# A change to a kernel

A Trainium2 kernel in Tile for eight cores. Each change is traced through the code before it is run; then its result is given, and at the end why.

## The inputs

From the reference program:

~~~python
D_MODEL = 1024
BATCH = 1
SEQ = 1024
DEPTH = 1
HEAD_DIM = 64
ROT_DIM = HEAD_DIM // 4
ROPE_THETA = 500000.0
NSA_HEADS = 8
NSA_KV_GROUPS = 2
NSA_HPG = NSA_HEADS // NSA_KV_GROUPS
CMP_BLOCK = 32
CMP_STRIDE = 16
CMP_HIDDEN = 256
SLC_BLOCK = 64
SLC_TOPK = 16
WINDOW = 512
NSA_QBLOCK = 64
FORCED_SCORE = 1e4
HGRN_HEADS = 4
HGRN_DK = 64
HGRN_DV = 64
HGRN_CHUNK = 64
MEM_HEADS = 4
MEM_TOKENS = 256
NSA_WIDTH = NSA_HEADS * HEAD_DIM
NSA_KV_WIDTH = NSA_KV_GROUPS * HEAD_DIM
HGRN_WIDTH = HGRN_HEADS * HGRN_DK
MEM_WIDTH = MEM_HEADS * HEAD_DIM
MIX_WIDTH = NSA_WIDTH + HGRN_WIDTH + MEM_WIDTH
IN_SIZES = (NSA_WIDTH, NSA_KV_WIDTH, NSA_KV_WIDTH, NSA_KV_WIDTH, NSA_KV_WIDTH, NSA_KV_WIDTH, NSA_KV_WIDTH,
            3 * NSA_HEADS, HGRN_WIDTH, HGRN_WIDTH, HGRN_WIDTH, HGRN_WIDTH, MEM_WIDTH)
IN_WIDTH = sum(IN_SIZES)
D_FF = 2816
EPS = 1e-6
MASK_VALUE = -1e30
kernel_name = "hybrid_nsa_hgrn2_memory_macaron"
~~~

The reference program's inputs, by name, type and shape, before any split over the cores:

~~~text
x: bfloat16 [1, 1024, 1024]
mem: bfloat16 [1, 256, 1024]
ffn1_norm: bfloat16 [1, 1024]
ffn1_w_gate: bfloat16 [1, 1024, 2816]
ffn1_w_up: bfloat16 [1, 1024, 2816]
ffn1_w_down: bfloat16 [1, 2816, 1024]
mix_norm: bfloat16 [1, 1024]
w_in: bfloat16 [1, 1024, 2584]
w_out: bfloat16 [1, 1024, 1024]
nsa_q_norm: bfloat16 [1, 64]
nsa_k_norm: bfloat16 [1, 64]
cmp_pos_k: bfloat16 [1, 32, 64]
cmp_w1_k: bfloat16 [1, 2048, 256]
cmp_w2_k: bfloat16 [1, 256, 64]
cmp_pos_v: bfloat16 [1, 32, 64]
cmp_w1_v: bfloat16 [1, 2048, 256]
cmp_w2_v: bfloat16 [1, 256, 64]
nsa_out_norm: bfloat16 [1, 512]
hgrn_lb_logits: bfloat16 [2, 256]
hgrn_out_norm: bfloat16 [1, 256]
mem_norm: bfloat16 [1, 1024]
mem_w_k: bfloat16 [1, 1024, 256]
mem_w_v: bfloat16 [1, 1024, 256]
mem_q_norm: bfloat16 [1, 64]
mem_k_norm: bfloat16 [1, 64]
mem_out_norm: bfloat16 [1, 256]
ffn2_norm: bfloat16 [1, 1024]
ffn2_w_gate: bfloat16 [1, 1024, 2816]
ffn2_w_up: bfloat16 [1, 1024, 2816]
ffn2_w_down: bfloat16 [1, 2816, 1024]
~~~

## The kernel

This version passes the check below. Parts that the changes do not touch are left out, as marked.

~~~python
from contextlib import ExitStack
import numpy as np
import ml_dtypes
import concourse.bass as bass
from concourse import mybir
F32 = mybir.dt.float32
F16 = mybir.dt.float16
BF16 = mybir.dt.bfloat16
U16 = mybir.dt.uint16
ACT = mybir.ActivationFunctionType
ALU = mybir.AluOpType
AX = mybir.AxisListType
# ... lines 13 to 20 left out
C_T, C_S, PW2 = 0, 128, 388
# ... lines 22 to 28 left out
def _consts():
# ... lines 30 to 34 left out
    id16 = np.eye(128, dtype=np.float16)
# ... lines 36 to 66 left out
    fix = np.concatenate([_u16(id16), _u16(masks), hm, _u16(d16)], axis=1)
# ... lines 68 to 74 left out
def _body(tc, nc, ins, outs, es):
# ... lines 76 to 82 left out
    V, S, G, T = nc.vector, nc.scalar, nc.gpsimd, nc.tensor
# ... lines 84 to 94 left out
    id16 = fix[:, 0:128].bitcast(F16)
# ... lines 96 to 139 left out
    zwm = cp.tile([128, 512], F16, name="zer")
    zer = zwm[:, 0:260]
# ... lines 142 to 146 left out
    def rstd_of(dst, ss, n):
        S.activation(dst, ss, ACT.Ln, bias=epsb[:dst.shape[0], 0:1], scale=1.0 / n)
        S.activation(dst, dst, ACT.Exp, scale=-0.5)
# ... lines 150 to 152 left out
    def sumsq_v(dst, src, n):
        junk = a2.tile([128, D], BF16, name="junkv", tag="sq", bufs=1)
        V.tensor_tensor_reduce(out=junk[:, :n], in0=src, in1=src, scale=1.0, scalar=0.0, op0=ALU.mult, op1=ALU.add, accum_out=dst)
# ... lines 156 to 158 left out
    def x_stat(hf):
# ... lines 160 to 163 left out
        for t in range(4):
            V.tensor_scalar(dgx[:, 4 * hf + t, :], id16, ssx[hf][:, t:t + 1], None, ALU.mult)
    def x_T(hf):
        sl = slice(4 * hf, 4 * hf + 4)
        for k in range(8):
# ... lines 169 to 173 left out
            else:
                S.activation(hTa[:, k, sl, :], pt[:], ACT.Copy, scale=gains[:, k:k + 1])
    FT = [(0, 128), (128, 128), (256, 96)]
    aT1 = ep.tile([128, 3, 8, 128], F16, name="aT1")
    def up_mm(hf, fi):
        sl = slice(4 * hf, 4 * hf + 4)
# ... lines 180 to 185 left out
    def up_act(hf, fi, pg, pu):
        sl = slice(4 * hf, 4 * hf + 4)
# ... lines 188 to 229 left out
    w1, w2, pos = {}, {}, {}
    for a in "kv":
        w1[a] = chunk()[:].rearrange("p a b -> p (a b)").rearrange("p (k f) -> p k f", f=256)
        nc.sync.dma_start(out=w1[a], in_=ins["cmp_w1_" + a][0].rearrange("(k p) f -> p k f", p=128))
# ... lines 234 to 239 left out
    for t in (ksa, kwa):
        G.memset(t[64:128].rearrange("p a b c -> p (a b c)"), 0.0)
        G.memset(t[64:68].rearrange("p a b c -> p (a b c)"), 1.0)
# ... lines 243 to 249 left out
    for t in (qA, qS, qW):
        G.memset(t[64:128].rearrange("p a b -> p (a b)"), 0.0)
        G.memset(t[96:97].rearrange("p a b -> p (a b)"), BIG)
    vm = op.tile([128, 2, 4, 65], F16, name="vm")
    G.memset(vm[:, :, :, 64:65], 1.0)
    def scaled_T(src, r, mul, gcol, dst, ks, evac=("V", "A")):
        dg = a2.tile([128, 128], F16, name="dg")
        V.tensor_scalar(dg[:], id16, r, mul, ALU.mult, ALU.mult)
        plain_T(src, dg[:], gcol, dst, ks, evac)
    def plain_T(src, dg, gcol, dst, ks, evac=("V", "A")):
        ks = list(ks)
        for i in range(0, len(ks), 4):
# ... lines 262 to 266 left out
            if evac[(i // 4) % len(evac)] == "V":
                V.tensor_tensor(dst[:, kk[0]:kk[0] + n, :], pt[:, :n, :], gains[:, gcol + kk[0]:gcol + kk[0] + n].unsqueeze(2).to_broadcast([128, n, 128]), ALU.mult)
            else:
                for j, k in enumerate(kk):
                    S.activation(dst[:, k, :], pt[:, j, :], ACT.Copy, scale=gains[:, gcol + k:gcol + k + 1])
# ... lines 272 to 276 left out
    def rope_to(dst, src, nh):
        t = a2.tile([128, 2, 8, 16], F32, name="ropet")
        bc = lambda a: a.unsqueeze(1).to_broadcast([128, nh, a.shape[1]])
# ... lines 280 to 282 left out
        V.tensor_tensor(dst[:, :, 0:16], t[:, 0, :nh, :], t[:, 1, :nh, :], ALU.add)
# ... lines 284 to 291 left out
    def head_fin(sq):
        n = sq.shape[1]
        ss = a2.tile([128, 8], F32, name="hss", bufs=4)
        V.tensor_reduce(ss[:, :n], sq, AX.X, ALU.add)
        rstd_of(ss[:, :n], ss[:, :n], 64)
        return ss[:, :n]
    def hg(j, n):
        return hgain[:, j:j + 1, :].to_broadcast([128, n, 64])
    def bch(r, n):
        return r.unsqueeze(2).to_broadcast([128, n, 64])
    def sigmoid(dst, src):
        S.activation(dst, src, ACT.Relu, bias=c80[:, 0:1])
        S.activation(dst, dst, ACT.Exp, bias=c80[:, 0:1], scale=-1.0)
        S.activation(dst, dst, ACT.Ln, bias=one1[:, 0:1])
        S.activation(dst, dst, ACT.Exp, scale=-1.0)
    def sig_steps(pairs):
        for i in range(4):
            for dst, src in pairs:
                if i == 0:
                    S.activation(dst, src, ACT.Relu, bias=c80[:, 0:1])
                elif i == 1:
                    S.activation(dst, dst, ACT.Exp, bias=c80[:, 0:1], scale=-1.0)
                elif i == 2:
                    S.activation(dst, dst, ACT.Ln, bias=one1[:, 0:1])
                else:
                    S.activation(dst, dst, ACT.Exp, scale=-1.0)
# ... lines 318 to 333 left out
    def down(c0, w):
        pt = piece(part, c0, w)
        m = 512 // w
        for t in range(0, 8, m):
            po = bank([128, m, w])
            for j in range(m):
                for fi, (f0, fw) in enumerate(FT):
                    T.matmul(po[:, j, :], aT1[:fw, fi, t + j, :], wd[:fw, fi, c0:c0 + w], start=fi == 0, stop=fi == 2)
            evac(pt[:, t:t + m, :], po[:])
# ... lines 343 to 347 left out
    def x1_piece(i, c0, w):
        acc = bank([128, 512])
        rc = piece(rcv, c0, w)
        for r in range(8):
            T.matmul(acc[:, :w], id16, rc[:, r, :], start=r == 0, stop=r == 7)
        cs = slice(c0, c0 + w)
        V.scalar_tensor_tensor(x1[:, cs], acc[:, :w], 0.5 / ASC, xo[:, cs], ALU.mult, ALU.add)
        sumsq(ss1[:, i:i + 1], x1[:, cs], w)
        V.tensor_scalar(x1s[:, cs], x1[:, cs], ASC, None, ALU.mult)
    kmT = op.tile([64, 4, 256], F16, name="kmT")
    ssm = op.tile([128, 2], F32, name="ssm")
    for t in range(2):
        sumsq(ssm[:, t:t + 1], memx[:, t, :], D)
    rstd_of(ssm[:], ssm[:], D)
    down(*PIECES[0])
    for t in range(2):
        scaled_T(memx[:, t, :], ssm[:, t:t + 1], 1.0, 24, memh[:, :, t * 128:(t + 1) * 128], range(8))
    down(*PIECES[1])
    down(*PIECES[2])
    def mem_mm(t):
        pk = bank([128, 2, 4, 64])
        for c, wt in enumerate((w_mk, w_mv)):
            for k in range(8):
                T.matmul(pk[:, c].rearrange("p a b -> p (a b)"), memh[:, k, t * 128:(t + 1) * 128], wt[:, k, :], start=k == 0, stop=k == 7)
        return pk
    def mem_post(t, pk):
        sq = head_sq([pk[:, 0]])
        S.copy(vm[:, t, :, 0:64], pk[:, 1])
        kmf = a2.tile([128, 4, 64], F32, name="kmf")
        V.tensor_tensor(kmf[:], pk[:, 0], hg(3, 4), ALU.mult)
        rm = head_fin(sq)
        kmn = a2.tile([128, 4, 64], F16, name="kmn")
        V.tensor_tensor(kmn[:], kmf[:], bch(rm, 4), ALU.mult)
        return kmn
    def mem_T(t, kmn):
        ptm = bank([64, 4, 128], F16)
        for h in range(4):
            T.transpose(ptm[:, h, :], kmn[:, h, :], id16)
        S.copy(kmT[:, :, t * 128:(t + 1) * 128], ptm[:])
    lbt = op.tile([128, 4], F32, name="lbt")
    V.tensor_tensor(lbt[:, 0:2], gains[:, 40:42], gains[:, 42:44], ALU.subtract)
    sigmoid(lbt[:, 0:2], lbt[:, 0:2])
    V.tensor_scalar(lbt[:, 2:4], lbt[:, 0:2], -1.0, 1.0, ALU.mult, ALU.add)
# ... lines 391 to 397 stand in the diff
    x1_piece(0, *PIECES[0])
    pk1 = mem_mm(1)
    x1_piece(1, *PIECES[1])
    x1_piece(2, *PIECES[2])
    es1.close()
    es2 = ExitStack()
    ap = es2.enter_context(tc.sbuf_pool(name="act", bufs=1, reuse_waits="tile"))
    def sum_rstd(ss, n, d):
        r = a2.tile([128, 1], F32, name="r1")
        V.tensor_reduce(r[:], ss[:, 0:n], AX.X, ALU.add)
        rstd_of(r[:], r[:], d)
        return r
    hT = ap.tile([128, 8, 128], F16, name="hT", tag="hT")
    r1 = sum_rstd(ss1, 3, D)
    mem_T(0, kmn0)
    warm(6)
    scaled_T(x1s, r1[:, 0:1], 1.0 / ASC, 8, hT, range(8))
    LAT, LATP = 0.14, 0.2
    ENG = {"V": V, "S": S, "G": G}
    steps, tl = [], {}
    s2bufs = 7
    CAP = {"bank": 8, "s2": s2bufs, "P": 6}
    def newtile(key, pool):
        if pool == "bank":
            tl[key] = bank([128, 512])
        elif pool == "P":
            tl[key] = a2.tile([128, 4, 128], F16, name="P", tag="P", bufs=CAP["P"])
        else:
            tl[key] = ap.tile([128, 512], F32, name="s2", tag="s2", bufs=s2bufs)
    def op_(eng, dur, fn, r="", w="", al="", lat=0.0, pri=0.0):
        durs = dict(zip(eng, dur)) if isinstance(dur, tuple) else {eng: dur}
        al = [tuple(a.split(":")) if ":" in a else (a, "bank") for a in al.split()]
        steps.append(dict(durs=durs, fn=fn, r=r.split(), w=w.split(), al=al, lat=lat, pri=pri))
    def run_steps(pre):
        n = len(steps)
        deps = [dict() for _ in range(n)]
# ... lines 434 to 468 left out
        for i in range(n - 1, -1, -1):
            rank[i] = mind[i] + steps[i]["lat"] + max([0.0] + [rank[j] + LAT for j in succ[i]])
# ... lines 471 to 479 left out
        while left_n:
# ... lines 481 to 516 left out
            done[i], eng_of[i] = st + d + steps[i]["lat"], e
# ... lines 518 to 527 left out
        for st, i, e, gap in order:
# ... lines 529 to 531 left out
            if e == "T" and gap > 0.6 and s["al"] and s["al"][0][1] == "bank":
                warm(min(8, int((gap - 0.1) / 0.27)), tl[s["al"][0][0]])
            s["fn"](ENG.get(e))
        return max(t for t in done)
    def cpy(e, dst, src):
        if e is S:
            S.copy(dst, src)
        else:
            e.tensor_copy(dst, src)
    def vw(key, h=None, parts=slice(0, 128), n=512, dt=F32):
        t = tl[key][parts]
        if len(t.shape) == 3:
            t = t.rearrange("p a b -> p (a b)")
        if dt != F32:
            t = t.bitcast(dt)
        t = t[:, :n]
        return t if h is None else t.rearrange("p (h d) -> p h d", h=h)
    def small(name, w):
        return ap.tile([128, w], F32, name=name)
    def step_proj(key, wt, w, dur):
        def f(e):
            for k in range(8):
                T.matmul(tl[key][:, :w], hT[:, k, :], wt[:, k, :w], start=k == 0, stop=k == 7)
# ... lines 555 to 562 left out
    G.memset(vpay[:, :, 64:65], 1.0)
    G.memset(ev1r[:, 0:4, :], 0)
# ... lines 565 to 567 left out
    rk = small("rk", 4)
# ... lines 569 to 571 left out
    kv3 = lambda: vw("kv", 8)
    kw3 = lambda: vw("kw", 4, n=256)
    step_proj("kv", w_kv, 512, 2.15)
    op_("S", .2, lambda e: S.activation(vw("sqk", 8)[:, 0:2, :], kv3()[:, 4:6, :], ACT.Square), r="kv", w="sqk", al="sqk:s2")
    op_("V", .2, lambda e: V.tensor_tensor(kn[:, :, 0, :], kv3()[:, 4:6, :], hg(1, 2), ALU.mult), r="kv", w="kn0")
    step_proj("kw", w_kw, 280, 1.2)
    op_("S", .2, lambda e: S.activation(vw("sqk", 8)[:, 2:4, :], kw3()[:, 0:2, :], ACT.Square), r="kw sqk", w="sqk1")
    op_("V", .2, lambda e: V.tensor_tensor(kn[:, :, 1, :], kw3()[:, 0:2, :], hg(1, 2), ALU.mult), r="kw", w="kn1")
    op_("V", .34, lambda e: V.tensor_reduce(rk[:], vw("sqk", 8)[:, 0:4, :], AX.X, ALU.add), r="sqk sqk1", w="rk")
# ... lines 581 to 583 left out
    op_("V", .34, lambda e: V.tensor_tensor(kr[:], kn[:], rk[:].rearrange("p (b g) -> p g b", b=2).unsqueeze(3).to_broadcast([128, 2, 2, 64]), ALU.mult), r="kn rk kn0 kn1", w="kr")
    def f_ptk(e):
        for g in range(2):
            T.transpose(vw("ptk", 2, n=256, dt=F16)[:, g, :], kr[:, g].rearrange("p b d -> p (b d)"), id16)
    op_("T", .14, f_ptk, r="kr", w="ptk", al="ptk")
    op_("V", .2, lambda e: V.tensor_copy(kpay, vw("ptk", 2, n=256, dt=F16)), r="ptk", w="kpay")
    op_("SV", (.16, .2), lambda e: cpy(e, vpay[:, 0:2, 0:64], kv3()[:, 6:8, :]), r="kv", w="vp0")
    op_("SV", (.16, .2), lambda e: cpy(e, vpay[:, 2:4, 0:64], kw3()[:, 2:4, :]), r="kw", w="vp1")
    def f_ag1(e):
        with tc.collective(replica_groups=GROUPS, shared_outs=[ev1r[:, 4:12, :]], sems=1) as cc:
            (recv,) = cc.sems
            inc = cc.remote_dma_broadcast_einops(ev1r[:, 4:12, :], pay1r[:], remote_sem=recv, repeat="R p f -> S p R f")
            cc.wait_inc(recv, inc, acquire=[ev1r[:, 4:12, :]])
    op_("G", .2, f_ag1, r="kpay vp0 vp1", w="ev1", lat=3.7)
    op_("V", .14, lambda e: V.tensor_copy(ksa[0:64, :, 0, :], kpay[0:64]), r="kpay", w="ksao")
    op_("V", .14, lambda e: V.tensor_copy(kwa[0:64, :, 0, :], kpay[64:128]), r="kpay", w="kwao")
    qn_ = lambda: vw("qn", 8)
    rq = small("rq", 8)
    qr = ap.tile([128, 8, 64], F16, name="qr")
    qa3 = lambda: vw("qa", 8)
    step_proj("qa", w_qa, 512, 2.15)
    op_("S", .48, lambda e: S.activation(vw("sqq"), vw("qa"), ACT.Square), r="qa", w="sqq", al="sqq:s2")
    op_("V", .6, lambda e: V.tensor_tensor(qn_(), qa3(), hg(0, 8), ALU.mult), r="qa", w="qn", al="qn:s2")
    op_("V", .6, lambda e: V.tensor_reduce(rq[:], vw("sqq", 8), AX.X, ALU.add), r="sqq", w="rq")
    step_rstd(rq[:], "rq", 64)
    op_("V", .75, lambda e: rope_to(qn_(), qn_(), 8), r="qn", w="qn")
    op_("V", .6, lambda e: V.tensor_tensor(qr[:], qn_(), bch(rq[:], 8), ALU.mult), r="qn rq", w="qr")
    def f_ptq(e):
        for h in range(8):
            T.transpose(vw("ptq", 8, slice(0, 64), 1024, F16)[:, h, :], qr[:, h, :], id16)
    op_("T", .55, f_ptq, r="qr", w="ptq", al="ptq")
    for g in range(2):
        hs = slice(4 * g, 4 * g + 4)
        op_("SV", (.48, .34), lambda e, hs=hs: cpy(e, qA[0:64, hs, :], vw("ptq", 8, slice(0, 64), 1024, F16)[:, hs, :]), r="ptq", w="qA%d" % g)
    for g in range(2):
        hs = slice(4 * g, 4 * g + 4)
        op_("GV", (.55, .2), lambda e, hs=hs: cpy(e, qS[0:64, hs], qA[0:64, hs]), r="qA%d" % g, w="qS%d" % g)
# ... lines 621 to 627 stand in the diff
    def f_ptc(e):
# ... lines 629 to 654 stand in the diff
    qh = ap.tile([128, 2, 128], F32, name="qh")
    E = ap.tile([128, 7, 256], F32, name="E", tag="E")
    Z = ap.tile([128, 7, 256], BF16, name="Z", tag="Z")
    vh = ap.tile([128, 4, 64], F16, name="vh")
    gh = ap.tile([128, 256], F32, name="gh")
    keT = ap.tile([128, 2, 128], BF16, name="keT")
    q2 = qh[:].rearrange("p a t -> p (a t)")
    k2 = kh[:].rearrange("p a t -> p (a t)")
    b = E[:, 5, :]
    def f_qf(e):
        for j in range(4):
            for k in range(8):
                T.matmul(vw("qf", 4)[:, j, :], w_qf[:, k, j * 128:(j + 1) * 128], hT[:, k, :], start=k == 0, stop=k == 7)
    op_("T", 2.15, f_qf, w="qf", al="qf")
    op_("S", .57, lambda e: S.activation(vw("sgf"), vw("qf"), ACT.Relu, bias=c80[:, 0:1]), r="qf", w="sgf", al="sgf:s2")
    op_("S", .52, lambda e: S.activation(vw("sgf"), vw("sgf"), ACT.Exp, bias=c80[:, 0:1], scale=-1.0), r="sgf", w="sgf")
    op_("S", .61, lambda e: S.activation(vw("sgf"), vw("sgf"), ACT.Ln, bias=one1[:, 0:1]), r="sgf", w="sgf")
    op_("S", .52, lambda e: S.activation(vw("sgf"), vw("sgf"), ACT.Exp, scale=-1.0), r="sgf", w="sgf")
    def f_fg(e):
        for p in range(2):
            V.tensor_scalar(fg[:, p, :], vw("sgf", 4)[:, 2 + p, :], lbt[:, 2 + p:3 + p], lbt[:, p:p + 1], ALU.mult, ALU.add)
    op_("V", .26, f_fg, r="sgf", w="fg")
    op_("S", .31, lambda e: S.activation(lf[:], fg[:], ACT.Ln), r="fg", w="lf")
    op_("V", .2, lambda e: V.tensor_scalar(kh[:], fg[:], -1.0, 1.0, ALU.mult, ALU.add), r="fg", w="kh")
    def f_scan(e):
        for p in range(2):
            V.tensor_tensor_scan(E[:, 5, p * 128:(p + 1) * 128], ones[:], lf[:, p, :], 0.0, ALU.mult, ALU.add)
    op_("V", .64, f_scan, r="lf", w="E5")
    bvw = lambda L: b.rearrange("p (n l) -> p n l", l=L)
    op_("V", .34, lambda e: V.tensor_tensor(E[:, 6, :].rearrange("p (n l) -> p n l", l=128), bvw(128)[:, :, 127:128].to_broadcast([128, 2, 128]), bvw(128), ALU.subtract), r="E5", w="E6")
    Ex = lambda: vw("Ex", 2)
    op_("S", .52, lambda e: S.activation(Ex(), E[:, 5:7, :], ACT.Exp), r="E5 E6", w="Ex", al="Ex:s2")
    op_("VG", (.34, .68), lambda e: e.tensor_tensor(Z[:, 6, :], Ex()[:, 1, :], k2, ALU.mult), r="Ex kh", w="Z6")
    def f_pke(e):
        for p in range(2):
            T.transpose(vw("pke", 2, n=256, dt=BF16)[:, p, :], Z[:, 6, p * 128:(p + 1) * 128], idb)
    op_("T", .14, f_pke, r="Z6", w="pke", al="pke")
    op_("SV", (.26, .2), lambda e: cpy(e, keT[:], vw("pke", 2, n=256, dt=BF16)), r="pke", w="keT")
    step_proj("ig", w_ig, 512, 2.15)
    op_("SV", (.26, .34), lambda e: cpy(e, vh[:], vw("ig", n=256).rearrange("p (h d) -> p h d", d=64)), r="ig", w="vh")
    op_("SV", (.26, .34), lambda e: cpy(e, gh[:], vw("ig")[:, 256:512]), r="ig", w="gh")
    def f_pst(e):
        pst = vw("pst", 2, n=128)
        for hd in range(4):
            p, hh = hd // 2, hd % 2
            T.matmul(pst[hh * 64:hh * 64 + 64, p, :], keT[:, p, hh * 64:hh * 64 + 64], vh[:, hd, :], start=True, stop=True)
    op_("T", .14, f_pst, r="keT vh", w="pst", al="pst")
    stp = pay2[:, C_S:C_S + 260].bitcast(F32)
    op_("SV", (.08, .08), lambda e: cpy(e, stp[:, 128:130], Ex()[:, 0, :].rearrange("p (a t) -> p a t", a=2)[:, :, 127]), r="Ex", w="p2e")
    op_("SV", (.16, .2), lambda e: cpy(e, stp[:, 0:128], vw("pst", n=128)), r="pst", w="p2s")
    ev2r = ap.tile([128, 8, PW2], U16, name="every2")
    ev2 = ev2r[:].bitcast(F16)
    def f_ag2(e):
        with tc.collective(replica_groups=GROUPS, shared_outs=[ev2r[:]], sems=1) as cc:
# ... lines 709 to 715 stand in the diff
        f0 = 0
        for n in (4, 4, 4, 4, 4, 2):
            w = n * 128
            for nm in ("gate", "up"):
                yield ("u", n, ins["ffn2_w_" + nm][0][:, f0:f0 + w].rearrange("(k p) f -> p k f", p=128), w, 8)
            f0 += w
        for c in range(2):
            for f in (0, 8, 16):
                n = min(8, 22 - f)
                yield ("d", n, ins["ffn2_w_down"][0][f * 128:(f + n) * 128, c * 512:(c + 1) * 512].rearrange("(k p) d -> p k d", p=128), 512, n)
    pieces2 = list(ffn2_pieces())
    def load2(n, pool, tag):
        while n and len(tiles2) < len(pieces2):
            kind, m, src, w, k = pieces2[len(tiles2)]
            t = pool.tile([128, 8, 512], BF16, name=tag, tag=tag)
            nc.sync.dma_start(out=t[:, :k, :w], in_=src)
            tiles2.append(t)
            n -= 1
    def f_late(e):
        nc.sync.dma_start(out=gate[:], in_=ev2r[0:1, 7, 0:8])
        for c in range(2):
            t = chunk()
            nc.sync.dma_start(out=t[:], in_=ins["w_out"][0][:, c * 512:(c + 1) * 512].rearrange("(k p) f -> p k f", p=128))
            w_o.append(t)
        load2(7, wp, "wchunk")
    op_("S", .07, lambda e: S.copy(gf, vw("kw", n=280)[:, 256:280]), r="kw", w="gf0")
    def step_sig(dst, src, al, dur, k0, k1):
        op_("S", dur, lambda e: S.activation(dst(), src(), ACT.Relu, bias=c80[:, 0:1]), r=k0, w=k1, al=al)
        op_("S", dur, lambda e: S.activation(dst(), dst(), ACT.Exp, bias=c80[:, 0:1], scale=-1.0), r=k1, w=k1)
        op_("S", dur, lambda e: S.activation(dst(), dst(), ACT.Ln, bias=one1[:, 0:1]), r=k1, w=k1)
        op_("S", dur, lambda e: S.activation(dst(), dst(), ACT.Exp, scale=-1.0), r=k1, w=k1)
    step_sig(lambda: gf, lambda: gf, "", .21, "gf0", "gf")
    step_sig(lambda: vw("sgg", n=256), lambda: gh[:], "sgg:s2", .4, "gh", "sgg")
    op_("GV", (.68, .34), lambda e: e.tensor_tensor(gh[:], gh[:], vw("sgg", n=256), ALU.mult), r="gh sgg", w="gh")
    kmn1 = ap.tile([128, 4, 64], F16, name="kmn1")
    kmf = ap.tile([128, 4, 64], F32, name="kmf1")
    rkm, rqm = small("rkm", 4), small("rqm", 4)
# ... lines 753 to 762 left out
    tl["pk1"] = pk1
    pkf = lambda c: pk1[:, c]
    op_("S", .26, lambda e: S.activation(vw("sqkm", 8)[:, 0:4, :], pkf(0), ACT.Square), r="pk1", w="sqkm", al="sqkm:s2")
    op_("SV", (.26, .34), lambda e: cpy(e, vm[:, 1, :, 0:64], pkf(1)), r="pk1", w="vm1")
    op_("V", .34, lambda e: V.tensor_tensor(kmf[:], pkf(0), hg(3, 4), ALU.mult), r="pk1", w="kmf")
    op_("V", .34, lambda e: V.tensor_reduce(rkm[:], vw("sqkm", 8)[:, 0:4, :], AX.X, ALU.add), r="sqkm", w="rkm")
    step_rstd(rkm[:], "rkm", 64)
    op_("VG", (.34, .68), lambda e: e.tensor_tensor(kmn1[:], kmf[:], bch(rkm[:], 4), ALU.mult), r="kmf rkm", w="kmn1")
    def f_T4(key, src, i):
        def f(e):
            for h in range(4):
                T.transpose(vw(key, 4, slice(0, 64), 512, F16)[:, h, :], src[:, h, :], id16)
        return f
    op_("T", .27, f_T4("ptkm", kmn1, id16), r="kmn1", w="ptkm", al="ptkm")
    op_("SV", (.48, .34), lambda e: cpy(e, kmT[:, :, 128:256], vw("ptkm", 4, slice(0, 64), 512, F16)), r="ptkm", w="kmT1")
    step_proj("qm", w_qm, 256, 1.1)
    op_("S", .26, lambda e: S.activation(vw("sqm", n=256), vw("qm", n=256), ACT.Square), r="qm", w="sqm", al="sqm:s2")
    op_("V", .34, lambda e: V.tensor_tensor(qmf[:], vw("qm", 4, n=256), hg(2, 4), ALU.mult), r="qm", w="qmf")
    op_("V", .34, lambda e: V.tensor_reduce(rqm[:], vw("sqm", 4, n=256), AX.X, ALU.add), r="sqm", w="rqm")
    step_rstd(rqm[:], "rqm", 64)
    op_("VG", (.34, .68), lambda e: e.tensor_tensor(qmn[:], qmf[:], bch(rqm[:], 4), ALU.mult), r="qmf rqm", w="qmn")
    op_("T", .27, f_T4("ptqm", qmn, id16), r="qmn", w="ptqm", al="ptqm")
    op_("SV", (.48, .34), lambda e: cpy(e, qmT[:], vw("ptqm", 4, slice(0, 64), 512, F16)), r="ptqm", w="qmT")
    for hp in range(2):
        k = "psm%d" % hp
        def f_s(e, k=k, hp=hp):
            for j in range(2):
                T.matmul(vw(k, 2)[:, j, :], qmT[:, hp * 2 + j, :], kmT[:, hp * 2 + j, :], start=True, stop=True)
        op_("T", .27, f_s, r="qmT kmT1", w=k, al=k)
        op_("V", .6, lambda e, k=k, hp=hp: V.tensor_reduce(nmm[:, hp * 2:hp * 2 + 2], vw(k, 2), AX.X, ALU.max, negate=True), r=k, w="nmm%d" % hp)
        for j in range(2):
            op_("S", .36, lambda e, k=k, h=hp * 2 + j, j=j: S.activation(pm()[:, h, :], vw(k, 2)[:, j, :], ACT.Exp, bias=nmm[:, h:h + 1]), r=k + " nmm%d" % hp + (" pm" if hp + j else ""), w="pm" if hp + j == 0 else "pm%d" % (2 * hp + j), al="" if hp + j else "pm:s2")
    def f_ptp(e):
        for j in range(8):
            T.transpose(vw("ptp", 8, n=1024, dt=F16)[:, j, :], pm()[:, j // 2, (j % 2) * 128:(j % 2) * 128 + 128], id16)
    op_("T", .55, f_ptp, r="pm pm1 pm2 pm3", w="ptp", al="ptp")
    op_("SV", (.9, .62), lambda e: cpy(e, pmT(), vw("ptp", 8, n=1024, dt=F16)), r="ptp", w="pmT", al="pmT:s2")
# ... lines 800 to 804 left out
    rlm = small("rlm", 4)
# ... lines 806 to 814 left out
    op_("V", .17, lambda e: V.tensor_scalar(dgm[:], id16, ssy[:, 1:2], None, ALU.mult), r="ssym", w="dgm")
    def step_mT(key, ks, dg, r, w):
# ... lines 817 to 821 left out
        op_("V", .17 * n, lambda e: V.tensor_tensor(mT[:, k0:k0 + n, :], vw(key, 4)[:, :n, :], gains[:, 32 + k0:32 + k0 + n].unsqueeze(2).to_broadcast([128, n, 128]), ALU.mult), r=key, w=w)
# ... lines 823 to 830 left out
    def bc4(m):
        return m.unsqueeze(1).to_broadcast([128, 4, 128])
    for g in range(2):
        op_("VG", (.55, .9), lambda e, g=g: cpy(e, ksa[0:64, g, 1:8, :], evk[0:64, g, 0:7]), r="ev1", w="ksa%d" % g)
        def f_gw(e, g=g):
            cpy(e, kwa[0:64, g, 1:4, :], wk[:, g, 1:4, :])
            cpy(e, kwa[0:64, g, 4, :], wk[:, g, 0, :])
        op_("G", .7, f_gw, r="ev1", w="kwa%d" % g)
        if g == 0:
            op_("G", .57, lambda e: cpy(e, vwin[:].rearrange("p r g d -> p r (g d)"), wsl[:, :, C_V + 130:C_V + 260]), r="ev1", w="vwin")
    def vsl(g, j):
        return vpay[:, g, :] if j == 0 else every1[:, 3 + j, C_V + g * 65:C_V + g * 65 + 65]
    def vwn(g, j):
        return vpay[:, 2 + g, :] if j == 0 else vwin[:, j if j < 4 else 0, g, :]
    def step_masked(key, mask, g, kt, j0, dst, r, w):
        def f(e):
            ps = vw(key, 4)
            T.matmul(ps, idb, bc4(mask), start=True, stop=True)
            for j in range(4):
                T.matmul(ps[:, j, :], qA[:, g * 4 + j, :], kt[:, g, j0, :], start=False, stop=True, skip_group_check=True)
        op_("T", .55, f, r=r, w=key, al=key)
        op_("V", .6, lambda e: V.tensor_reduce(dst, vw(key, 4), AX.X, ALU.max), r=key, w=w)
    def step_fin(g, br):
        qt, mx = ((qS, mxs), (qW, mxw))[br]
        nm = small("nm%d%d" % (g, br), 4)
        nmz = ap.tile([128, 4, 4], F16, name="nmz%d%d" % (g, br))
        ks = ["mx%d%d%s" % (g, br, x) for x in (["o"] + ["%d%d" % (j, c) for j in range(4) for c in range(2)] if br == 0 else ["o"] + ["%d" % j for j in range(4)])]
        def f(e):
            V.tensor_reduce(nm[:], mx[:, g * 4:g * 4 + 4, :], AX.X, ALU.max, negate=True)
            V.tensor_tensor(nmz[:], nm[:].unsqueeze(2).to_broadcast([128, 4, 4]), d16, ALU.mult)
        op_("V", .31, f, r=" ".join(ks), w="nmz%d%d" % (g, br))
        key = "pn%d%d" % (g, br)
        def f2(e):
            for h in range(4):
                T.matmul(vw(key, 4)[64:68, h, :], nmz[:, h, :], id16, start=True, stop=True)
        op_("T", .3, f2, r="nmz%d%d" % (g, br), w=key, al=key)
        op_("SV", (.48, .6), lambda e: cpy(e, qt[64:68, g * 4:g * 4 + 4, :], vw(key, 4)[64:68]), r=key + " q%s%d" % ("SW"[br], g), w="q%s%dn" % ("SW"[br], g))
    for g in range(2):
        step_masked("mo%d" % g, m_own, g, ksa, 0, mxs[:, g * 4:g * 4 + 4, 0], "qA%d ksao" % g, "mx%d0o" % g)
        for j in range(4):
            for c in range(2):
                h, n, key = g * 4 + j, (512, 384)[c], "ms%d%d%d" % (g, j, c)
                op_("T", (.27, .2)[c], lambda e, g=g, h=h, c=c, n=n, key=key: T.matmul(tl[key][:, :n], qA[:, h, :], ksa[:, g, 1 + 4 * c:1 + 4 * c + n // 128, :], start=True, stop=True),
                    r="qA%d ksa%d" % (g, g), w=key, al=key)
                op_("V", (.6, .47)[c], lambda e, h=h, c=c, n=n, key=key: V.tensor_reduce(mxs[:, h, 1 + c:2 + c], tl[key][:, :n], AX.X, ALU.max), r=key, w="mx%d0%d%d" % (g, j, c))
        step_fin(g, 0)
        step_masked("mf%d" % g, m_far, g, kwa, 4, mxw[:, g * 4:g * 4 + 4, 0], "qA%d kwa%d" % (g, g), "mx%d1o" % g)
        for j in range(4):
            h, key = g * 4 + j, "mw%d%d" % (g, j)
            def f_w(e, g=g, h=h, key=key):
                ps = vw(key, 4)
                T.matmul(ps, qA[:, h, :], kwa[:, g, 0:4, :], start=True, stop=True)
                T.matmul(ps[:, 0, :], idb, m_own, start=False, stop=True, skip_group_check=True)
            op_("T", .34, f_w, r="qA%d kwa%d kwao" % (g, g), w=key, al=key)
            op_("V", .6, lambda e, h=h, key=key: V.tensor_reduce(mxw[:, h, 1:2], tl[key][:], AX.X, ALU.max), r=key, w="mx%d1%d" % (g, j))
        step_fin(g, 1)
    oo = [[ap.tile([128, 4, 64], F32, name="oo%d%d" % (g, k)) for k in range(3)] for g in range(2)]
    for g in range(2):
        for br in range(2):
            qt, kt = ((qS, ksa), (qW, kwa))[br]
            nt, po = (8, 5)[br], "po%d%d" % (g, br)
            qk, kk = "q%s%d q%s%dn" % ("SW"[br], g, "SW"[br], g), ("ksa%d ksao" % g, "kwa%d kwao vwin" % g)[br]
            for j in range(nt):
                u = "%d%d%d" % (g, br, j)
                mask = m_ownT if j == 0 else (m_farT if (br == 1 and j == 4) else None)
                def f_sc(e, g=g, j=j, u=u, mask=mask, kt=kt, qt=qt):
                    ps = vw("sc" + u, 4)
                    if mask is not None:
                        T.matmul(ps, idb, bc4(mask), start=True, stop=False)
                    T.matmul(ps, kt[:, g, j, :], qt[:, g * 4:g * 4 + 4, :], start=mask is None, stop=True)
                op_("T", .27 if mask is None else .54, f_sc, r=qk + " " + kk, w="sc%s unit" % u, al="sc%s P%s:P" % (u, u))
# ... lines 902 to 912 stand in the diff
                V.reciprocal(ls[:], o[:, :, 64])
                fc = facs[:, 1 + br, g * 4:g * 4 + 4]
                V.tensor_tensor(fc, ls[:], gates[:, g * 4:g * 4 + 4, 1 + br], ALU.mult)
                V.tensor_tensor(oo[g][1 + br][:], o[:, :, 0:64], fc.unsqueeze(2).to_broadcast([128, 4, 64]), ALU.mult)
            op_("V", .75, f_fin, r=po + " gf", w="oo%d%d" % (g, 1 + br))
    AT = ap.tile([128, 4, 128], BF16, name="AT")
    ATv = AT[:].rearrange("s (p h) t -> s p h t", h=2)
    op_("V", .34, lambda e: V.scalar_tensor_tensor(qh[:], vw("sgf", 4)[:, 0:2, :], 0.125, vw("qf", 4)[:, 0:2, :], ALU.mult, ALU.mult), r="sgf qf", w="qh")
    for li, L in enumerate([64, 32, 16]):
        op_("GV", (.57, .34), lambda e, li=li, L=L: e.tensor_tensor(E[:, li, :].rearrange("p (n l) -> p n l", l=2 * L), bvw(2 * L),
# ... lines 923 to 930 stand in the diff
            hv = lambda a, half=half, L=L: a.rearrange("p (n h l) -> p n h l", h=2, l=L)[:, :, half, :]
            op_("GV", (.41, .2), lambda e, li=li, src=src, hv=hv: e.tensor_tensor(hv(Z[:, li, :]), hv(E[:, li, :]), hv(src), ALU.mult), r="EA " + sk, w="Z%d%d" % (li, half))
    op_("GV", (.68, .34), lambda e: e.tensor_tensor(Z[:, 3, :], E[:, 3, :], q2, ALU.mult), r="EB qh", w="Z3")
    op_("GV", (.68, .34), lambda e: e.tensor_tensor(Z[:, 4, :], E[:, 4, :], k2, ALU.mult), r="EB kh", w="Z4")
    op_("GV", (.68, .34), lambda e: e.tensor_tensor(Z[:, 5, :], Ex()[:, 0, :], q2, ALU.mult), r="Ex qh", w="Z5")
    for hh in range(2):
        r_ = slice(hh * 64, hh * 64 + 64)
        def f_pA(e, hh=hh, r_=r_):
            pA = vw("pA%d" % hh, 2, n=256)
            T.matmul(tl["pA%d" % hh][:, 0:256], id16, zer[:, 0:256], start=True, stop=True)
            for p in range(2):
                for li, L in enumerate([64, 32, 16]):
                    for n in range(64 // L):
                        s0 = 2 * L * n
                        c = p * 128 + s0
                        T.matmul(pA[s0:s0 + L, p, s0 + L:s0 + 2 * L], Z[r_, li, c:c + L], Z[r_, li, c + L:c + 2 * L],
                                 start=False, stop=True, skip_group_check=True)
        op_("T", .8, f_pA, r="Z00 Z01 Z10 Z11 Z20 Z21", w="pA%d" % hh, al="pA%d" % hh)
        def f_pD(e, hh=hh, r_=r_):
            for p in range(2):
                c = slice(p * 128, p * 128 + 128)
                T.matmul(vw("pD%d" % hh, 2, n=256)[:, p, :], Z[r_, 4, c], Z[r_, 3, c], start=True, stop=True)
        op_("T", .14, f_pD, r="Z3 Z4", w="pD%d" % hh, al="pD%d" % hh)
        op_("SV", (.26, .34), lambda e, hh=hh: cpy(e, ATv[:, :, hh, :], vw("pA%d" % hh, 2, n=256)), r="pA%d" % hh, w="AT%d" % hh)
        op_("V", .34, lambda e, hh=hh: V.copy_predicated(ATv[:, :, hh, :], hmk[:, 3:4, :].to_broadcast([128, 2, 128]), vw("pD%d" % hh, 2, n=256)), r="pD%d" % hh, w="AT%d" % hh)
    sev = ev2[:, :, C_S:C_S + 260].bitcast(F32)
    wsuf = ap.tile([128, 8, 2], F32, name="wsuf")
    decm = ap.tile([128, 8, 2], F32, name="decm")
    stb = ap.tile([128, 2, 64], BF16, name="stb")
    smk = ap.tile([128, 7, 128], BF16, name="smk")
    def f_st(e):
        e.tensor_tensor(decm[:], sev[:, :, 128:130], svt[:, 0:8].unsqueeze(2).to_broadcast([128, 8, 2]), ALU.mult)
        e.tensor_tensor(decm[:], decm[:], svt[:, 8:16].unsqueeze(2).to_broadcast([128, 8, 2]), ALU.add)
        e.memset(wsuf[:, 6, :], 1.0)
        for r in range(5, -1, -1):
            e.tensor_tensor(wsuf[:, r, :], wsuf[:, r + 1, :], decm[:, r + 1, :], ALU.mult)
        e.tensor_tensor(wsuf[:, 0:7, :], wsuf[:, 0:7, :], svt[:, 0:7].unsqueeze(2).to_broadcast([128, 7, 2]), ALU.mult)
    op_("G", 2.3, f_st, r="ev2", w="wsuf")
    for p in range(2):
        op_("GV", (.9, .5), lambda e, p=p: e.tensor_tensor(smk[:, :, p * 64:p * 64 + 64], sev[:, 0:7, p * 64:p * 64 + 64], wsuf[:, 0:7, p:p + 1].to_broadcast([128, 7, 64]), ALU.mult), r="wsuf ev2", w="smk%d" % p)
    def f_st2(e):
        for r in range(7):
            T.matmul(tl["st"][:, 0:128], idb, smk[:, r, :], start=r == 0, stop=r == 6)
    op_("T", .5, f_st2, r="smk0 smk1", w="st", al="st")
    op_("SV", (.16, .2), lambda e: cpy(e, stb[:].rearrange("p a b -> p (a b)"), tl["st"][:, 0:128]), r="st", w="stb")
# ... lines 976 to 979 left out
    for hh in range(2):
        def f_poi(e, hh=hh):
            r_ = slice(hh * 64, hh * 64 + 64)
# ... lines 983 to 987 left out
    roh = small("roh", 4)
    for hh in range(2):
        op_("SV", (.16, .2), lambda e, hh=hh: cpy(e, ohi[:].rearrange("t (p h) v -> t p h v", h=2)[:, :, hh, :], vw("poi%d" % hh, 2, n=128)), r="poi%d" % hh, w="ohi%d" % hh)
    op_("V", .34, lambda e: V.tensor_tensor(oh[:], vw("poh", 4, n=256), ohi[:], ALU.add), r="poh ohi0 ohi1", w="oh")
    op_("S", .26, lambda e: S.activation(vw("sqo", 8)[:, 0:4, :], oh[:], ACT.Square), r="oh", w="sqo", al="sqo:s2")
    op_("V", .34, lambda e: V.tensor_reduce(roh[:], vw("sqo", 8)[:, 0:4, :], AX.X, ALU.add), r="sqo", w="roh")
# ... lines 994 to 996 left out
    step_mT("pmx45", (4, 5), id16, "mixg", "mT45")
    hid16 = ap.tile([128, 2, 4, 64], F16, name="hid16")
    hid = lambda: vw("hid").rearrange("p (h j n) -> p h j n", h=2, j=4)
    def f_hid(e, ht):
        eT = ev2[:, :, C_T:C_T + 128].rearrange("p r (h b j n) -> p r h b j n", h=2, b=2, j=4)
        hv = hid()[:, ht].rearrange("p j (r n) -> p j r n", n=8)
        ea = eT[:, :, ht, 0].rearrange("p r j n -> p j r n")
        eb = eT[:, :, ht, 1].rearrange("p r j n -> p j r n")
        e.tensor_tensor(hv[:, :, :, 0:7], ea[:, :, :, 0:7], eb[:, :, :, 1:8], ALU.add)
        e.tensor_tensor(hv[:, :, 0:7, 7], ea[:, :, 0:7, 7], eb[:, :, 1:8, 0], ALU.add)
        e.tensor_copy(hv[:, :, 7, 7], ea[:, :, 7, 7])
    op_("GV", (1.0, .6), lambda e: f_hid(e, 0), r="ev2", w="hid0", al="hid:s2")
    op_("GV", (1.0, .6), lambda e: f_hid(e, 1), r="ev2 hid0", w="hid")
    op_("GV", (.7, .34), lambda e: e.tensor_scalar(vw("hidc"), vw("hid"), -80.0, None, ALU.max), r="hid hid0", w="hidc", al="hidc:s2")
    op_("S", .52, lambda e: S.activation(vw("hidc"), vw("hidc"), ACT.Exp, scale=-1.0), r="hidc", w="hidc")
    op_("S", .61, lambda e: S.activation(vw("hidc"), vw("hidc"), ACT.Ln, bias=one1[:, 0:1]), r="hidc", w="hidc")
    op_("S", .52, lambda e: S.activation(vw("hidc"), vw("hidc"), ACT.Exp, scale=-1.0), r="hidc", w="hidc")
    op_("V", .6, lambda e: V.tensor_tensor(hid16[:].rearrange("p h j n -> p (h j n)"), vw("hid"), vw("hidc"), ALU.mult), r="hid hid0 hidc", w="hid16")
    vc = ap.tile([64, 2, 65], F16, name="vc")
    G.memset(vc[:, :, 64:65], 1.0)
# ... lines 1017 to 1021 left out
    h64 = slice(0, 64)
    def f_pc(e):
        for j in range(4):
            for ht in range(2):
                T.matmul(vw("pc", 4, h64, 256)[:, j, :], hid16[:, ht, j, :], w2["kv"[j // 2]][:, ht, :], start=ht == 0, stop=ht == 1)
    op_("T", .28, f_pc, r="hid16", w="pc", al="pc")
    op_("S", .16, lambda e: S.activation(sqc[:], vw("pc", 4, h64, 256)[:, 0:2, :], ACT.Square), r="pc", w="sqc")
    op_("SV", (.16, .2), lambda e: cpy(e, vc[:, :, 0:64], vw("pc", 4, h64, 256)[:, 2:4, :]), r="pc", w="vc")
    op_("V", .2, lambda e: V.tensor_reduce(ssc[:], sqc[:], AX.X, ALU.add), r="sqc", w="ssc")
    op_("V", .2, lambda e: V.tensor_tensor(kcf[:], vw("pc", 4, h64, 256)[:, 0:2, :], hgain[0:64, 1:2, :].to_broadcast([64, 2, 64]), ALU.mult), r="pc", w="kcf")
    step_rstd(ssc[:], "ssc", 64)
    op_("V", .2, lambda e: V.tensor_tensor(kcn[:], kcf[:], ssc[:].unsqueeze(2).to_broadcast([64, 2, 64]), ALU.mult), r="kcf ssc", w="kcn")
    def f_kcT(e):
        for g in range(2):
            T.transpose(vw("ptkc", 2, h64, 128, F16)[:, g, :], kcn[:, g, :], id16[0:64, 0:64])
    op_("T", .14, f_kcT, r="kcn", w="ptkc", al="ptkc")
    op_("SV", (.16, .16), lambda e: cpy(e, kcT[:], vw("ptkc", 2, h64, 128, F16)), r="ptkc", w="kcT")
    def f_psc(e):
        psc = vw("psc", 8)
        T.matmul(psc, idb, cmk.unsqueeze(1).to_broadcast([128, 8, 64]), start=True, stop=True)
        for h in range(8):
            T.matmul(psc[:, h, :], qA[0:64, h, :], kcT[:, h // 4, :], start=False, stop=True, skip_group_check=True)
    op_("T", .6, f_psc, r="qA0 qA1 kcT", w="psc", al="psc")
    mc = small("mc", 8)
    nmzc = ap.tile([128, 8, 4], F16, name="nmzc")
    nrow = lambda: vw("nrow", 8, slice(0, 4), 1024, F16)
    def f_mc(e):
        V.tensor_reduce(mc[:], vw("psc", 8), AX.X, ALU.max, negate=True)
        for g in range(2):
            V.scalar_tensor_tensor(nmzc[:, 4 * g:4 * g + 4, :], mc[:, 4 * g:4 * g + 4].unsqueeze(2).to_broadcast([128, 4, 4]), BIG, d16, ALU.min, ALU.mult)
    op_("V", .92, f_mc, r="psc", w="nmzc")
    for g in range(2):
        key = "pnc%d" % g
        def f_pn(e, g=g, key=key):
            for h in range(4):
                T.matmul(vw(key, 4, slice(0, 4))[:, h, :], nmzc[:, 4 * g + h, :], id16, start=True, stop=True)
        op_("T", .3, f_pn, r="nmzc", w=key, al=key)
        op_("SV", (.48, .6), lambda e, g=g, key=key: cpy(e, nrow()[:, 4 * g:4 * g + 4, :], vw(key, 4, slice(0, 4))), r=key + (" nrow" if g else ""), w="nrow1" if g else "nrow", al="" if g else "nrow:s2")
        def f_cp(e, g=g):
            ps = vw("cs%d" % g, 4, h64)
            T.matmul(ps, idb[0:64, 0:64], cmkT.unsqueeze(1).to_broadcast([64, 4, 128]), start=True, stop=False)
            T.matmul(ps, kcT[:, g, :], qA[0:64, 4 * g:4 * g + 4, :], start=False, stop=False)
            T.matmul(ps, on4[:], nrow()[:, 4 * g:4 * g + 4, :], start=False, stop=True)
        op_("T", .8, f_cp, r="kcT qA%d nrow%s" % (g, " nrow1" if g else ""), w="cs%d" % g, al="cs%d cP%d:P" % (g, g))
        op_("S", .48, lambda e, g=g: S.activation(tl["cP%d" % g][0:64], vw("cs%d" % g, 4, h64), ACT.Exp), r="cs%d" % g, w="cP%d" % g)
        def f_co(e, g=g):
            for h in range(4):
                T.matmul(vw("co%d" % g, 4, n=260)[:, h, :], tl["cP%d" % g][0:64, h, :], vc[:, g, :], start=True, stop=True)
        op_("T", .14, f_co, r="cP%d vc" % g, w="co%d" % g, al="co%d" % g)
        def f_cf(e, g=g):
# ... lines 1072 to 1077 left out
            V.tensor_tensor(oo[g][0][:], o[:, :, 0:64], fc.unsqueeze(2).to_broadcast([128, 4, 64]), ALU.mult)
        op_("V", 1.0, f_cf, r="co%d gf" % g, w="oo%d0" % g)
    x2, x2s, ss2 = x1, x1s, ss1
    rn = small("rn", 1)
    for g in range(2):
        op_("GV", (.68, .34), lambda e, g=g: e.tensor_tensor(oo[g][0][:], oo[g][0][:], oo[g][1][:], ALU.add), r="oo%d0 oo%d1" % (g, g), w="oo%d0" % g)
        op_("VG", (.34, .68), lambda e, g=g: e.tensor_tensor(mixh[:, g * 256:g * 256 + 256].rearrange("p (h d) -> p h d", d=64), oo[g][0][:], oo[g][2][:], ALU.add), r="oo%d0 oo%d2" % (g, g), w="mix%d" % g)
        op_("S", .4, lambda e, g=g: sumsq(ssn[:, g:g + 1], mixh[:, g * 256:g * 256 + 256], 256), r="mix%d" % g, w="ssn%d" % g)
        step_mT("pmx%d" % g, (2 * g, 2 * g + 1), id16, "mix%d" % g, "mT%d" % g)
    op_("V", .08, lambda e: V.tensor_reduce(rn[:], ssn[:], AX.X, ALU.add), r="ssn0 ssn1", w="rn")
    step_rstd(rn[:], "rn", 512)
    op_("Q", .01, f_late, r="ev2", w="late")
    def f_mm(e, key, ks, c, first, last):
        for i, k in enumerate(ks):
            T.matmul(tl[key][:], mT[:, k, :], w_o[c][:, k, :], start=first and i == 0, stop=last and i == len(ks) - 1)
    for c in range(2):
        cs = slice(c * 512, c * 512 + 512)
        op_("T", 1.08, lambda e, c=c: f_mm(e, "pr%d" % c, (6, 7, 4, 5), c, True, True), r="mT67 mT45 late", w="pr%d" % c, al="pr%d" % c)
        op_("V", .6, lambda e, c=c, cs=cs: V.tensor_tensor(x2[:, cs], tl["pr%d" % c][:], x1[:, cs], ALU.add), r="pr%d" % c, w="x2%d" % c)
# ... lines 1097 to 1099 left out
    for c in range(2):
        cs = slice(c * 512, c * 512 + 512)
        op_("V", .6, lambda e, c=c, cs=cs: V.scalar_tensor_tensor(x2[:, cs], tl["pq%d" % c][:], rn[:, 0:1], x2[:, cs], ALU.mult, ALU.add), r="pq%d rn x2%d" % (c, c), w="x2%d" % c)
        op_("S", .6, lambda e, c=c, cs=cs: sumsq(ss2[:, c:c + 1], x2[:, cs], 512), r="x2%d" % c, w="ss2%d" % c)
        op_("V", .34, lambda e, cs=cs: V.tensor_scalar(x2s[:, cs], x2[:, cs], ASC, None, ALU.mult), r="x2%d" % c, w="x2s%d" % c)
# ... lines 1105 to 1126 left out
    for pi, (c0, w) in enumerate([(0, 256), (256, 256), (512, 256), (768, 128), (896, 128)]):
        po = bank([128, 512])
        for f in range(22):
            T.matmul(po[:, :w], aT2[:, f, :], tiles2[12 + 3 * (c0 // 512) + f // 8][:, f % 8, c0 % 512:c0 % 512 + w], start=f == 0, stop=f == 21)
        yb = op.tile([128, w], BF16, name="yb%d" % pi)
        V.scalar_tensor_tensor(yb[:], po[:, :w], 0.5 / ASC, x2[:, c0:c0 + w], ALU.mult, ALU.add)
# ... lines 1133 to 1140 left out
~~~

## The check

Each version is built for the chip and then run in the instruction-level simulator with its race detector on. The run must end, and the outputs must be finite and agree with the reference within bounds. A version can fail by a data race, a semaphore race, a deadlock, NaN or inf, wrong values, a read of memory that it has not written, or a refusal by the build. The simulator fills memory that was never written with NaN and refuses most reads of bytes that still belong to an earlier tile. Tile gives a tile its slot at its first write; tiles of one tag take their slots in the order in which the code first writes them, while other ready work may be reordered; a deadlock over slots is found when the kernel is built.

## Change 1, to the kernel above

~~~diff
--- before.py
+++ after.py
@@ -391,7 +391,7 @@
     ppos = bank([128, 2, 16])
     for ai, a in enumerate("kv"):
         T.matmul(ppos[:, ai, :], pos[a][:], idb[:16, :16], start=True, stop=True)
-    posT = op.tile([128, 2, 16], F32, name="posT")
+    posT = op.tile([128, 2, 16], BF16, name="posT")
     S.copy(posT[:], ppos[:])
     pk0 = mem_mm(0)
     kmn0 = mem_post(0, pk0)
@@ -621,7 +621,7 @@
         op_("GV", (.55, .2), lambda e, hs=hs: cpy(e, qW[0:64, hs], qA[0:64, hs]), r="qA%d" % g, w="qW%d" % g)
     pay2r = ap.tile([128, PW2], U16, name="pay2")
     pay2 = pay2r[:].bitcast(F16)
-    kcab = ap.tile([128, 2, 4, 64], F16, name="kcab")
+    kca = ap.tile([128, 4, 64], F16, name="kca")
     op_("V", .5, lambda e: rope_to(krc[:, 0:2, :], kv3()[:, 0:2, :], 2), r="kv", w="krc0")
     op_("SV", (.13, .2), lambda e: cpy(e, krc[:, 0:2, 16:64], kv3()[:, 0:2, 16:64]), r="kv", w="krc1")
     op_("SV", (.16, .2), lambda e: cpy(e, krc[:, 2:4, :], kv3()[:, 2:4, :]), r="kv", w="krc2")
@@ -629,26 +629,30 @@
         for j in range(4):
             T.transpose(vw("ptc", 4, slice(0, 64), 512, F16)[:, j, :], krc[:, j, :], id16)
     op_("T", .27, f_ptc, r="krc0 krc1 krc2", w="ptc", al="ptc")
-    def f_kcab(e, ab, ai, h):
-        pev = vw("ptc", 4, slice(0, 64), 512, F16).rearrange("p j (n l two) -> p j n l two", l=8, two=2)
-        r = slice(64 * h, 64 * h + 64)
-        V.tensor_tensor(kcab[r, ab, 2 * ai:2 * ai + 2, :].rearrange("p j (n l) -> p j n l", l=8),
-                        pev[:, 2 * ai:2 * ai + 2, :, :, h],
-                        posT[r, ai, ab * 8:ab * 8 + 8].unsqueeze(1).unsqueeze(1).to_broadcast([64, 2, 8, 8]), ALU.add)
-    for ai in range(2):
-        for ab in range(2):
-            for h in range(2):
-                op_("V", .2, lambda e, a=(ab, ai, h): f_kcab(e, *a), r="ptc", w="kcab%d%d%d" % (ai, ab, h))
+    for h in range(2):
+        op_("SV", (.26, .2), lambda e, h=h: cpy(e, kca[64 * h:64 * h + 64].rearrange("p j c -> p (j c)"), vw("ptc", None, slice(0, 64), 512, F16).rearrange("p (c two) -> p c two", two=2)[:, :, h]), r="ptc", w="kca%d" % h)
+    def f_hp(e):
+        for ht in range(2):
+            for ai in range(2):
+                for k in range(16):
+                    T.matmul(tl["hp"][:, 2 * ht + ai:2 * ht + ai + 1], w1["kv"[ai]][:, k, ht * 128:(ht + 1) * 128], posT[:, ai, k:k + 1], start=k == 0, stop=k == 15)
+    op_("T", 1.6, f_hp, w="hp", al="hp")
+    hps = small("hps", 4)
+    op_("SV", (.07, .07), lambda e: cpy(e, hps[:], tl["hp"][:, 0:4]), r="hp", w="hps")
     def f_psT(e, ai):
         o = vw("psT", n=128).rearrange("p (h b j n) -> p h b j n", h=2, b=2, j=4)
         for ht in range(2):
             for ab in range(2):
                 for lp in range(8):
                     T.matmul(o[:, ht, ab, 2 * ai:2 * ai + 2, :], w1["kv"[ai]][:, ab * 8 + lp, ht * 128:(ht + 1) * 128],
-                             kcab[:, ab, 2 * ai:2 * ai + 2, lp::8], start=lp == 0, stop=lp == 7)
-    op_("T", .9, lambda e: f_psT(e, 0), r="kcab000 kcab001 kcab010 kcab011", w="psT", al="psT")
-    op_("T", .9, lambda e: f_psT(e, 1), r="psT kcab100 kcab101 kcab110 kcab111", w="psT1")
-    op_("SV", (.16, .2), lambda e: cpy(e, pay2[:, C_T:C_T + 128], vw("psT", n=128)), r="psT psT1", w="p2t")
+                             kca[:, 2 * ai:2 * ai + 2, lp::8], start=lp == 0, stop=lp == 7)
+    op_("T", .9, lambda e: f_psT(e, 0), r="kca0 kca1", w="psT", al="psT")
+    op_("T", .9, lambda e: f_psT(e, 1), r="psT kca0 kca1", w="psT1")
+    p2v = pay2[:, C_T:C_T + 128].rearrange("p (h b c) -> p h b c", h=2, b=2)
+    psv = lambda: vw("psT", n=128).rearrange("p (h b c) -> p h b c", h=2, b=2)
+    op_("V", .2, lambda e: V.tensor_tensor(p2v[:, :, 0, :].rearrange("p h (a c) -> p h a c", a=2), psv()[:, :, 0, :].rearrange("p h (a c) -> p h a c", a=2),
+                                           hps[:].rearrange("p (h a) -> p h a", h=2).unsqueeze(3).to_broadcast([128, 2, 2, 16]), ALU.add), r="psT psT1 hps", w="p2t")
+    op_("SV", (.13, .15), lambda e: cpy(e, p2v[:, :, 1, :], psv()[:, :, 1, :]), r="psT psT1", w="p2u")
     fg = ap.tile([128, 2, 128], F32, name="fg")
     lf = ap.tile([128, 2, 128], F32, name="lf")
     kh = ap.tile([128, 2, 128], F32, name="kh")
@@ -709,7 +713,7 @@
             (recv,) = cc.sems
             inc = cc.remote_dma_broadcast_einops(ev2r[:], pay2r[:], remote_sem=recv, repeat="R p f -> S p R f")
             cc.wait_inc(recv, inc, acquire=[ev2r[:]])
-    op_("G", .2, f_ag2, r="p2t p2e p2s ev1", w="ev2", lat=3.6)
+    op_("G", .2, f_ag2, r="p2t p2u p2e p2s ev1", w="ev2", lat=3.6)
     gate = cp.tile([1, 8], U16, name="gate")
     w_o, tiles2 = [], []
     def ffn2_pieces():
@@ -902,11 +906,9 @@
                 op_("S", .48, lambda e, u=u: S.activation(tl["P" + u][:], vw("sc" + u, 4), ACT.Exp), r="sc" + u, w="P" + u)
                 def f_pv(e, g=g, br=br, j=j, u=u, po=po, nt=nt):
                     o = vw(po, 4, n=260)
-                    if j == 0:
-                        T.matmul(tl[po][:, 0:260], id16, zer, start=True, stop=True, skip_group_check=True)
                     for h in range(4):
-                        T.matmul(o[:, h, :], tl["P" + u][:, h, :], (vsl, vwn)[br](g, j), start=False, stop=j == nt - 1, skip_group_check=True)
-                op_("T", .14 + (.14 if j == 0 else 0), f_pv, r="P" + u + " ev1", w=po, al=po if j == 0 else "")
+                        T.matmul(o[:, h, :], tl["P" + u][:, h, :], (vsl, vwn)[br](g, j), start=j == 0 and h == 0, stop=j == nt - 1, skip_group_check=True)
+                op_("T", .14, f_pv, r="P" + u + " ev1", w=po, al=po if j == 0 else "")
             def f_fin(e, g=g, br=br, po=po):
                 ls = a2.tile([128, 4], F32, name="ls", bufs=4)
                 o = vw(po, 4, n=260)
@@ -923,8 +925,8 @@
                                                           bvw(2 * L)[:, :, L - 1:L].to_broadcast([128, 128 // L, 2 * L]), ALU.subtract), r="E5", w="E%d" % li)
     op_("GV", (.57, .34), lambda e: e.tensor_tensor(E[:, 3, :].rearrange("p (n l) -> p n l", l=16), bvw(16), bvw(16)[:, :, 7:8].to_broadcast([128, 16, 16]), ALU.subtract), r="E5", w="E3")
     op_("VG", (.2, .45), lambda e: e.tensor_scalar(E[:, 4, :], E[:, 3, :], -1.0, None, ALU.mult), r="E3", w="E4")
-    op_("V", .87, lambda e: V.scalar_tensor_tensor(E[:, 0:3, :], E[:, 0:3, :], -1.0, E[:, 0:3, :], ALU.mult, ALU.min), r="E0 E1 E2", w="EA")
-    op_("S", .72, lambda e: S.activation(E[:, 0:3, :], E[:, 0:3, :], ACT.Exp), r="EA", w="EA")
+    op_("S", .72, lambda e: S.activation(E[:, 0:3, :], E[:, 0:3, :], ACT.Abs), r="E0 E1 E2", w="EA")
+    op_("S", .72, lambda e: S.activation(E[:, 0:3, :], E[:, 0:3, :], ACT.Exp, scale=-1.0), r="EA", w="EA")
     op_("S", .5, lambda e: S.activation(E[:, 3:5, :], E[:, 3:5, :], ACT.Exp), r="E3 E4", w="EB")
     for li, L in enumerate([64, 32, 16]):
         for half, src, sk in ((0, k2, "kh"), (1, q2, "qh")):
~~~

### Trace

1. The hunks in the diff's order.
   - `posT` goes from F32 to BF16, same shape [128, 2, 16], pool `op`.
   - `kcab` [128, 2, 4, 64] F16 is replaced by `kca` [128, 4, 64] F16, pool `ap`.
   - Eight `f_kcab` adds become two `kca%d` copies from the bank `ptc`. `f_hp` (64 matmuls, new bank key `hp`), the tile `hps` [128, 4] F32 and its copy are added. `f_psT` reads `kca`. The `p2t` copy splits into an add with `hps` (b=0) and a copy `p2u` (b=1).
   - `f_ag2` waits for `p2u` as well.
   - `f_pv` drops its zeroing matmul into the `po` bank and puts `start` on j=0, h=0 only.
   - The VectorE `-|x|` on `E[:, 0:3]` becomes a ScalarE Abs, and the Exp gains `scale=-1.0`.

2. `posT`. `S.copy(posT[:], ppos[:])` reads fp32 PSUM and writes bf16 SBUF, which is legal for ScalarE. The narrow-write rule concerns PSUM destinations only. `ppos` comes from `pos[a]` as the stationary operand against the 16-column identity `idb[:16, :16]`, so column k holds row k of `pos[a]`. Rounding to bf16 is at most a few parts in a thousand of a small bias, and nothing if `pos` is bf16 already. The old user, an add with `posT[r, ai, ...]`, is gone; the new one is a matmul operand, for which 16 bits suit.

3. `kca` indexing. `vw("ptc", None, slice(0, 64), 512, F16)` takes [64, 512] fp32, bitcasts to [64, 1024] fp16, keeps 512 and returns it flat because h is None. Flat index is j·128+t. Split as `(c two)`, it gives c = j·64 + t//2 and two = t%2.
   - h=0, c=0: token 0 of j=0 goes to `kca[0:64, 0, 0]`.
   - h=1, c=100: j=1, c'=36, token 73 goes to `kca[64:128, 1, 36]`.
   - h=1, c=255: j=3, token 127.
   The old view had t = n·16 + l·2 + two, so c' = n·8+l: the same place as the old `kcab`. Destination 256 elements against source 256. Both halves of the partitions are written, by h=0 and h=1.

4. Is this copy legal on either engine? It is a strided fp16 read of PSUM on partitions 0–63, written to SBUF at 0 or 64. The Trainium skill (PSUM page) lets ScalarE and VectorE read any dtype at a multiple of its element size; h=1 starts at byte 2, which is a multiple of 2. One PSUM input only. The old adds already moved data from 0–63 to 64–127.

5. `f_psT`. `kca[:, 2 * ai:2 * ai + 2, lp::8]` has 2×8 columns, matching `o[:, ht, ab, 2ai:2ai+2, :]`. For ab=1, lp=3 the weight row block is 11, token offset 2·11+h = 22+h, that is offset 6+h in the second 16-token half; `kca` column n·8+3 holds token 16n+6+h. They agree. Both calls wait on `kca0 kca1`, covering all 128 contraction rows. Each lp chain finishes before the next `start`, so the bank-wide clearing of bits costs nothing.

6. Is the position bias equivalent? Formerly, half ab got positions k = ab·8..ab·8+7, and `f_hid` added `ea[n] + eb[n+1]`. So each valid block received all 16 k once. Now `f_hp` sums k=0..15 of `w1[:, k]` against `posT[:, ai, k]`, and that total is added to b=0 alone. For n=0..62 the sum is the same. Block 63 is `e.tensor_copy(hv[:, :, 7, 7], ea...)` and now gets the full bias instead of half. With stride 16, length 32 and 1024 tokens there are 63 valid blocks, so block 63 starts at 1008 and needs tokens to 1039. No causal query can use it; the mask `cmk` is added in `f_psc` and `cmkT` in `f_cp`. The mask values are left out, but the old value of block 63 was already an incomplete block. Its value stays finite.

7. `hp` layout. Column is 2·ht+ai: 0, 1, 2, 3. `hps` split `(h a)` gives h=ht, a=ai. `psv()` is [128, 2, 2, 32]; its c=32 splits into a=2, c=16 with j=2·ai+g, hence a=ai. All three operands are [128, 2, 2, 16]. Only `psv` is in PSUM; `hps` is SBUF fp32, and the output is fp16 SBUF. The two writes cover b=0 and b=1, which are all 128 elements of `C_T`.

8. `hp` accumulation. Column 0 runs k=0..15 to the end, then column 1's `start` clears the bank's bits, not column 0's data. The last trip is column 3, k=15. `hps` reads four columns, each written. All partitions are written since w1's slice has 128 columns. `w1` and `posT` are written before the steps run; nothing needs an entry in `r` because neither is written by a step.

9. Does the added bank risk a slot cycle? `hp` depends on no other step, is freed after `hps`, and `psT` needs it only through `p2t`. `CAP["bank"]` governs the emission order, and `newtile` is called as steps are emitted. The scheduler lines are left out; no printed line makes `hp` wait for a bank holder. `w1` chunks are reused only by `f_late`, which waits `ev2`, hence `f_ag2`, hence `p2t` and `hps`. `f_ag2` names `p2u`, so the broadcast does not precede that half.

10. `f_pv` without zeros. Is column group h=1 accumulated onto stale data? At j=0, h=0 `start` is True: the Trainium skill says this clears the bits of the whole 2 KiB bank on the quadrants written, here all four because P's h slice has 128 columns. It overwrites columns 0–64. h=1 (65–129), h=2 and h=3 (195–259) find clear bits and overwrite. At j=1 all four add; at j=7 or j=4 they add and stop. This is the skill's named idiom of one `first_mm` per bank with disjoint columns.

11. Can anything break the order there? If h=1 ran before h=0, its bits would be cleared and j=1 would overwrite it. The four matmuls read the same `P` tile and the same `V` rows, become ready together, and two TensorE accesses to a bank keep queue order. MATMULs complete in program order. j=0 must be emitted first because its `al` creates `tl[po]`. A `warm` into `tl[po]` comes before `s["fn"]`, so its bits are cleared by h=0. `f_fin` reads columns 0–259, all written. `zer` keeps its use in `f_pA`.

12. Abs and Exp. The old value was min(-x, x) = -|x|, then Exp. Now |x|, then exp(-1·|x|): the same, at most 1, so finite. Abs is a cheap function found in every table set by the skill. Input rows 0–2 come from `E0 E1 E2`, named in `r`; Exp names `EA`, and `Z` waits on `EA`. Two ScalarE instructions in place need a semaphore, which the framework supplies from the tile access.

13. Weighing. Every renamed read has a writer, each layout agrees, and SBUF shrinks slightly. The riskiest access is the `start=False` matmul of h=1 at j=0 on an unzeroed bank; `start=j == 0 and h == 0` just before it closes that. What remains is the unseen step scheduler with one more bank key. The forecast is that the version passes.

Verdict before the run: it passes the check (chance of passing: 90 in 100).

### Result

The version passed the check.

## Why change 1 passed

A near version produced NaN or inf:

~~~text
concourse.bass_interp.WorkerFailure: Worker process crashed during simulation: 1 (exit code 1), 2 (exit code 1), 3 (exit code 1), 4 (exit code 1), 5 (exit code 1), 6 (exit code 1), 7 (exit code 1), 8 (exit code 1)
Worker 1 raised bass_rust.NonfiniteError: ls_1634 has 384 nonfinite elements, 75%
(The other workers' errors are in this exception's `raised`, and on stderr.)
~~~

From that version to this one:

~~~diff
--- before.py
+++ after.py
@@ -908,5 +908,5 @@
                     o = vw(po, 4, n=260)
                     for h in range(4):
-                        T.matmul(o[:, h, :], tl["P" + u][:, h, :], (vsl, vwn)[br](g, j), start=j == 0, stop=j == nt - 1, skip_group_check=True)
+                        T.matmul(o[:, h, :], tl["P" + u][:, h, :], (vsl, vwn)[br](g, j), start=j == 0 and h == 0, stop=j == nt - 1, skip_group_check=True)
                 op_("T", .14, f_pv, r="P" + u + " ev1", w=po, al=po if j == 0 else "")
             def f_fin(e, g=g, br=br, po=po):
~~~

The place most easily broken is the `po` bank after the zeroing matmul went. Four heads share one 2 KiB bank, at columns 0–64, 65–129, 130–194 and 195–259. The PSUM page gives the deciding rule: a matmul with `first_mm` clears the written bits of its whole bank on the quadrants it writes, not the data. A later matmul without it overwrites where the bit is clear and adds where it is set. With `start=j == 0 and h == 0`, head 0 clears once; heads 1 to 3 overwrite their columns at j=0, and every head adds from j=1.

The near version has `start=j == 0`. Each head's start clears the earlier heads' bits, so after j=0 only head 3's bits are set. At j=1 heads 0 to 2 overwrite and lose their own-block sum. The message fits: `ls_1634 has 384 nonfinite elements, 75%` is three of the four columns of the [128, 4] tile `ls`, and `V.reciprocal(ls[:], o[:, :, 64])` writes it. Likely the remaining blocks summed to zero there, as `G.memset(ev1r[:, 0:4, :], 0)` suggests for window slots without a predecessor; the views `every1` and `wsl` are not printed, and the message does not say which branch this `ls` belongs to.

The bias move and the Abs also hold, by the layouts and by exp(-|x|).

The trace in hindsight. The forecast was right. Steps 10 and 11 decided it: one clearing matmul per bank, with head 0 first, which is exactly what the near version lacks. Step 9 rested partly on left-out lines: the scheduler, and every other caller of `chunk()`, so its claim that `w1` chunks are "reused only by `f_late`" is not proved by the printed code. Step 6 left the mask values open. The pass settles that the build found no slot cycle with the extra bank key `hp`, and that the fuller bias in block 63 keeps the outputs within bounds. It settles nothing about the chip, where this version was not run.

To carry over. When a zeroing matmul is dropped from a PSUM bank that several accumulation groups, open at once, share, check that only the first of their matmuls issued in that bank and quadrant carries the start flag, and that the groups use disjoint columns.
